# A change to a kernel

A Trainium2 kernel in raw Bass. Each change is traced through the code before it is run; then its result is given, and at the end why.

## The inputs

From the reference program:

~~~python
D_MODEL = 1024
BATCH = 1
SEQ = 256
DEPTH = 2
CTX_LEN = 256
GRID_W = 64
CHUNK = 128
BRANCH_W = 512
N_BRANCH = 3
N_HEADS_RWKV = 8
HEAD_DIM_RWKV = BRANCH_W // N_HEADS_RWKV
DECAY_LORA = 64
AAA_LORA = 64
MV_LORA = 32
GATE_LORA = 128
N_HEADS_RET = 4
HEAD_DIM_RET = BRANCH_W // N_HEADS_RET
N_HEADS_HGRN = 4
HEAD_DIM_HGRN = BRANCH_W // N_HEADS_HGRN
D_FF = 4 * D_MODEL
ROPE_BASE = 10000.0
NORM_EPS = 1e-6
RWKV_LN_EPS = 64e-5
L2_EPS = 1e-12
RWKV_SIZES = (BRANCH_W, BRANCH_W, BRANCH_W, DECAY_LORA, DECAY_LORA, AAA_LORA, AAA_LORA, GATE_LORA)
N_RWKV_IN = 3 * BRANCH_W + 2 * DECAY_LORA + 2 * AAA_LORA + GATE_LORA
N_RET_IN = 4 * BRANCH_W
N_HGRN_IN = 5 * BRANCH_W
N_GATE_IN = N_BRANCH * D_MODEL
N_IN = N_RWKV_IN + N_RET_IN + N_HGRN_IN + N_GATE_IN
kernel_name = 'hybrid_rwkv7_retnet_hgrn2_prefix_dit'
~~~

The reference program's inputs, by name, type and shape:

~~~text
x: float32 [1, 256, 1024]
c: float32 [1, 1024]
ctx: float32 [1, 256, 1024]
c_ctx: float32 [1024]
ada_w: float32 [2, 1024, 6144]
ada_b: float32 [2, 6144]
norm1_w: float32 [2, 1024]
norm2_w: float32 [2, 1024]
w_in: float32 [2, 1024, 9600]
rwkv_mu: float32 [2, 1920]
rwkv_w0: float32 [2, 2, 512]
rwkv_w_up: float32 [2, 2, 64, 512]
rwkv_a0: float32 [2, 2, 512]
rwkv_a_up: float32 [2, 2, 64, 512]
rwkv_g_up: float32 [2, 128, 512]
rwkv_k_k: float32 [2, 512]
rwkv_k_a: float32 [2, 512]
rwkv_r_k: float32 [2, 512]
rwkv_lnx_w: float32 [2, 512]
rwkv_lnx_b: float32 [2, 512]
rwkv_v0: float32 [1, 512]
rwkv_v_down: float32 [1, 1024, 32]
rwkv_v_up: float32 [1, 32, 512]
ret_decay: float32 [2, 2, 4]
hgrn_lb: float32 [2, 2, 512]
hgrn_norm_w: float32 [2, 512]
w_branch: float32 [2, 3, 512, 1024]
w_out: float32 [2, 1024, 1024]
mlp_w1: float32 [2, 1024, 4096]
mlp_w2: float32 [2, 4096, 1024]
final_norm_w: float32 [1024]
~~~

## The kernel

This version passes the check below. Parts that the changes do not touch are left out, as marked.

~~~python
import numpy as np
import concourse.bass as bass
import concourse.mybir as mybir
from contextlib import ExitStack
F32 = mybir.dt.float32
F32R = mybir.dt.float32r
U32 = mybir.dt.uint32
ALU = mybir.AluOpType
ACT = mybir.ActivationFunctionType
P = 128
D = 1024
KT = D // P
N = 512
NC = 256
L = 2
BW = 512
NT = BW // P
C = 64
M = N // C
FF = 4 * D
GRID = 64
# ... lines 22 to 28 stand in the diff
K_STRICT, K_INCL, K_LEV = 512, 640, 768
K_HLEV = 1152
# ... lines 31 to 37 left out
PARTS = dict(mu=15, w0=8, a0=8, kk=4, ka=4, rk=4, lnw=4, lnb=4, v0=4, lb=8, hnw=4, n1=8, n2=8, adab=48, dec=8)
# ... lines 39 to 51 left out
RT_A = 11264
RT_CS, RT_LAG, RT_STRIP = 10240, 14336, 16640
RT_QK, RT_V, RT_O, RT_ROT = 19712, 21760, 23808, 25344
RW_D = [4096, 11776]
RW_SCR, RW_KK, RW_SQ, RW_KS, RW_VT = 19456, 21504, 22016, 22528, 23040
RW_RKV, RW_SMALL, RW_W, RW_VD = 23552, 25088, 26624, 28928
(KR, BT, KTI, LT, TT, ABT, MT, AKT, RR, YK, BTT, KTT, WW) = (
    0, 1024, 1536, 2048, 2560, 3072, 3584, 4096, 4608, 5120, 6144, 6656, 7168)
HG_F, HG_Q, HG_K, HG_A, HG_V, HG_T = 6144, 10240, 14336, 18432, 24576, 26624
# ... lines 61 to 75 stand in the diff
    out += [("ret", l, c, j) for c in range(NT) for j in range(3)]
    out += [("small", l, j) for j in range(3 if l == 0 else 4)]
    out += [("rw", l, c, j) for c in range(NT) for j in (1, 0, 2)]
    out += [("hf", l, h, j) for h in range(4) for j in range(4)]
    return out + [("hi", l, q) for q in range(4)]
def split_order(l):
    out = mixer_order(l)
    for f in range(KT):
        out += [("ga", l, f, b) for b in range(3)] + [("br", l, f, 0), ("br", l, f, 2)]
# ... lines 85 to 88 left out
def schedule_slots():
    out = []
    def ada(*place):
        for what in ADA_AT.get(place, ()):
            if what is not None:
                out.extend(("ada", *what, q) for q in range(4))
    for l in range(L):
        ada("start", l)
        for key in split_order(l):
            out.append(key)
            if key[0] == "ret" and key[3] == 1:
                ada("rk", l, key[2])
# ... lines 101 to 108 stand in the diff
        self.sem, self.name, self.log, self.known, self.n = ctx.enter_context(nc.semaphore(name)), name, log, known, 0
    def step(self, key=None, by=1):
        self.n += by
        if key is not None:
            self.also(key)
        return by
    def also(self, key):
        assert key not in self.log, key
        self.log[key] = (self.name, self.n)
    def at(self, *key):
        if self.known is None:
            return 1
        name, n = self.known[key]
        assert name == self.name, (key, name, self.name)
        return n
# ... lines 124 to 126 left out
        self.loaded, self.held, self.where, self.before = loaded, held, {}, []
# ... lines 128 to 130 left out
        self.before = sorted({self.held[i] for i in range(b, b + self.width) if i in self.held}, key=str)
# ... lines 132 to 136 left out
        drained = [self.known[("drained", *key)] for key in self.before]
# ... lines 138 to 141 left out
def build_program(nc, known, wts, wsm, vec, con, rcon, xin, xscr, vscr, out):
    log = {}
    with ExitStack() as ctx:
        place = {}
        def sb(name, shape, dt=F32):
            t = ctx.enter_context(nc.sbuf_tensor(name, shape, dt))
            place[name] = nc.sbuf_base - 4 * int(np.prod(shape[1:]))
            return t
        ring = sb("weight_ring", [P, RING, SLOT])
        high = sb("weights_high", [P, HIGHS, SLOT], F32R)
        hT = sb("normed", [P, KT, N])
        normed_hi = sb("normed_high", [P, KT, N], F32R)
        vfirst = sb("v_first", [P, NT, N])
# ... lines 155 to 162 stand in the diff
        ring_r = same_place("weight_ring", "weight_ring_parts", [P, RING, SLOT])
        hT_r = same_place("normed", "normed_low_part", [P, KT, N])
# ... lines 165 to 178 left out
        mid_filled, out_filled = counter("mid_filled"), counter("out_filled")
        vec_cond, act_cond = counter("vec_cond"), counter("act_cond")
        vec_norm, act_norm = counter("vec_norm"), counter("act_norm")
        vec_ret, act_ret, pool_ret = counter("vec_ret"), counter("act_ret"), counter("pool_ret")
        vec_rwkv, act_rwkv, pool_rwkv = counter("vec_rwkv"), counter("act_rwkv"), counter("pool_rwkv")
# ... lines 184 to 186 left out
        weights = [counter(f"weights_{i}") for i in range(RING)]
        loaded_vectors, loaded_x = counter("loaded_vectors"), counter("loaded_x")
        loaded_constants = counter("loaded_constants")
        loaded_ret_constants, loaded_small_weights = counter("loaded_ret_constants"), counter("loaded_small_weights")
# ... lines 191 to 206 left out
        split_at = {key: i for i, key in enumerate(splits)}
        def wk(off, n=N):
            return work[:, off:off + n]
# ... lines 210 to 226 left out
        def by_blocks(at, other, b, n, within=1):
# ... lines 228 to 230 left out
        def live(l):
            return [(0, 0, NC), (1, NC, N)] if l < L - 1 else [(1, NC, N)]
# ... lines 233 to 238 stand in the diff
        def ada_steps(rows, what):
            if what is None:
# ... lines 241 to 243 left out
        ret_order = [("P", 0), ("R", 0), ("P", 1), ("A", 0), ("R", 1), ("O", 0), ("P", 2), ("A", 1), ("N", 0), ("R", 2),
                     ("O", 1), ("P", 3), ("A", 2), ("N", 1), ("R", 3), ("O", 2), ("A", 3), ("N", 2), ("O", 3), ("N", 3)]
# ... lines 246 to 255 left out
        def _(eng):
            mm = nc.tensor.matmul
            def slot(*key):
                i = slot_at[key]
                eng.wait_ge(weights[i % RING].sem, 16 * (i // RING + 1))
                return ring[:, i % RING, :]
            def split(*key):
                i, n = slot_at[key], split_at[key]
                eng.wait_ge(vec_split.sem, vec_split.at("weights split", n))
# ... lines 265 to 304 left out
            def tile_sum(rhs, key, n):
# ... lines 306 to 308 left out
                mm(ps[:, 0:n], ones, rhs, start=True, stop=True).then_inc(dense_filled.sem, dense_filled.step(key))
# ... lines 310 to 323 left out
            def norm(l, which):
# ... lines 325 to 331 left out
                mm(ps[:, 0:t1 - t0], ones, work[:, TN + 2560:TN + 2560 + t1 - t0], start=True, stop=True).then_inc(
                    out_filled.sem, out_filled.step(("squares summed", l, which)))
            rows = []
            def modulation(*place):
                for what in ADA_AT.get(place, ()):
                    finished = ada_steps(rows, what)
                    if what is not None:
# ... lines 339 to 350 stand in the diff
                        ps = outb.fill("ada columns", *before)
                        for free in outb.freed():
                            eng.wait_ge(*free)
                        for j in range(4):
                            last = mm(ps[:, 2 * j:2 * j + 2], wk(ROWS2 + P * j, P), kcol(K_SEL, 2), start=True, stop=True)
                        last.then_inc(out_filled.sem, out_filled.step(("ada columns", *before)))
            eng.wait_ge(loaded_vectors.sem, loaded_vectors.at("vectors"))
            eng.wait_ge(act_cond.sem, act_cond.at("cond silu"))
            for l in range(L):
                lo, w, m0 = first_query(l)
                modulation("start", l)
                if l == 0:
                    norm(l, 1)
                for q in range(4):
                    tokens_out("rv", split("rv", l, q), l, q, range(4), True)
                for what, c in ret_order:
                    qk = RT_QK + 1024 * (c % 2)
                    A = RT_A + 1536 * (c % 2)
# ... lines 369 to 373 left out
                    if what == "A":
                        eng.wait_ge(vec_ret.sem, vec_ret.at("roped", l, c))
# ... lines 376 to 394 left out
                        eng.wait_ge(vec_ret.sem, vec_ret.at("drained", "rA", l, c, 2))
                        eng.wait_ge(act_ret.sem, act_ret.at("drained", "rv tile", l, 3))
# ... lines 397 to 431 left out
                        eng.wait_ge(act_rwkv.sem, act_rwkv.at("drained", "small", l, 3))
# ... lines 433 to 480 left out
                        eng.wait_ge(act_rwkv.sem, act_rwkv.at("drained", "vT", l, c))
# ... lines 482 to 490 left out
                                eng.wait_ge(vec_rwkv.sem, vec_rwkv.at("drained", "l1", l, c, d))
                            else:
                                eng.wait_ge(vec_rwkv.sem, vec_rwkv.at("drained", "dT", l, c, d, j - 1))
# ... lines 494 to 499 left out
                            eng.wait_ge(act_rwkv.sem, act_rwkv.at("drained", "Z", l, c, d, j))
                            if j > 1:
                                eng.wait_ge(vec_rwkv.sem, vec_rwkv.at("drained", "dR", l, c, d, j - 1))
# ... lines 503 to 515 left out
                        eng.wait_ge(vec_rwkv.sem, vec_rwkv.at("drained", "dR", l, c, d, 5))
# ... lines 517 to 522 left out
                        eng.wait_ge(act_rwkv.sem, act_rwkv.at("drained", "uk", l, c, d))
# ... lines 524 to 541 left out
                                    eng.wait_ge(vec_rwkv.sem, vec_rwkv.at("S", l, c, d, i))
                                if i == 1:
                                    eng.wait_ge(vec_rwkv.sem, vec_rwkv.at("drained", "pt", l, c, d))
# ... lines 545 to 559 left out
                                eng.wait_ge(vec_rwkv.sem, vec_rwkv.at("S", l, c, d, i))
# ... lines 561 to 564 left out
                                eng.wait_ge(vec_rwkv.sem, vec_rwkv.at("drained", "rr", l, c, d))
# ... lines 566 to 577 left out
                                last.then_inc(out_filled.sem, out_filled.step(("O", l, c, d)))
# ... lines 579 to 625 left out
                def hout(h):
                    eng.wait_ge(act_hgrn.sem, act_hgrn.at("drained", "hl", l, h, 7))
                    eng.wait_ge(act_hgrn.sem, act_hgrn.at("drained", "hl", l, h, 8))
                    if h == 0:
                        eng.wait_ge(act_hgrn.sem, act_hgrn.at("drained", "hi tile", l, 3))
# ... lines 631 to 633 left out
                    A = HG_A + 1536 * h
# ... lines 635 to 653 left out
                for h in range(4):
# ... lines 655 to 658 left out
                    mm(ps[:, 0:w], ones, wk(HG_T + 512 + 512 * (h % 2))[:, lo:N], start=True, stop=True).then_inc(
                        mid_filled.sem, mid_filled.step(("hN", l, h)))
                t0, t1 = rspan(l)
                eng.wait_ge(act_hgrn.sem, act_hgrn.at("drained", "hf", l, 3, 3))
                for f in range(KT):
                    for b in range(3):
                        gate = split("ga", l, f, b)
                        ps = dense.fill("ga", l, f, b)
                        for free in dense.freed():
                            eng.wait_ge(*free)
# ... lines 669 to 676 stand in the diff
                        ps = dense.fill("br", l, f, b)
                        for free in dense.freed():
# ... lines 679 to 719 left out
        def _(eng):
            tt, ts, stt, cp = (nc.vector.tensor_tensor, nc.vector.tensor_scalar, nc.vector.scalar_tensor_tensor,
# ... lines 722 to 731 left out
                        vec_hgrn.sem, vec_hgrn.step(("drained", "hd", l, h) if half else None))
# ... lines 733 to 786 left out
            def weights_low(upto):
                while split_low[0] < upto:
                    n = split_low[0]
                    split_low[0] += 1
                    i = slot_at[splits[n]]
                    o = slice(0, slot_size(splits[n]))
                    eng.wait_ge(weights[i % RING].sem, 16 * (i // RING + 1))
                    eng.wait_ge(act_split.sem, act_split.at("weights high", n))
                    tt(ring_r[:, i % RING, o], ring[:, i % RING, o], high[:, n % HIGHS, o].bitcast(F32), ALU.subtract).then_inc(
# ... lines 796 to 802 stand in the diff
            t = [dcol(D_TMP + 8 * i, 8) for i in range(4)]
            tt(t[0], lbs[0], lbs[1], ALU.max).then_inc(vec_cond.sem, vec_cond.step())
# ... lines 805 to 810 left out
            tt(t[3], t[1], t[2], ALU.add).then_inc(vec_cond.sem, vec_cond.step())
# ... lines 812 to 818 left out
            tt(t[3], t[1], t[2], ALU.add).then_inc(vec_cond.sem, vec_cond.step())
# ... lines 820 to 824 left out
            ts(dcol(D_OML, 16), dcol(D_LOW, 16), -1.0, 1.0, ALU.mult, ALU.add).then_inc(vec_cond.sem, vec_cond.step())
            eng.wait_ge(vec_cond.sem, vec_cond.n)
            rows = []
            def modulation(*place):
                for what in ADA_AT.get(place, ()):
                    for l_, a in ada_steps(rows, what):
                        eng.wait_ge(out_filled.sem, out_filled.at("ada columns", l_, a))
                        ps = outb.get("ada columns", l_, a)[:, 0:8].rearrange("p (j s) -> p j s", s=2)
                        bias = pcol(l_, "adab", 4 * a, 4).rearrange("p (j s) -> p j s", s=1).broadcast_to([P, 4, 2])
                        tt(mods[l_][:, 4 * a:4 * a + 4, :], ps, bias, ALU.add).then_inc(vec_cond.sem, vec_cond.step(("drained", "ada columns", l_, a)))
                        eng.wait_ge(vec_cond.sem, vec_cond.n)
            def norm_scale(l, dst, sc, w):
                wb = pcol(l, w, 0, 8).rearrange("p (j s) -> p j s", s=1).broadcast_to([P, 8, 2])
                stt(dcol(dst, 16).rearrange("p (j s) -> p j s", s=2), mods[l][:, sc:sc + 8, :], 1.0, wb,
                    ALU.add, ALU.mult).then_inc(vec_cond.sem, vec_cond.step(("norm scale", l, w)))
                eng.wait_ge(vec_cond.sem, vec_cond.n)
            eng.wait_ge(loaded_constants.sem, loaded_constants.at("constants"))
            for l in range(L):
                lo, w, m0 = first_query(l)
                modulation("start", l)
                norm_scale(l, D_WS1, 8, "n1")
                ts(dcol(D_HMU, 15), pcol(l, "mu", 0, 15), 0.5, None, ALU.mult).then_inc(vec_cond.sem, vec_cond.step())
                eng.wait_ge(vec_cond.sem, vec_cond.n)
                ts(dcol(D_QMU, 15), pcol(l, "mu", 0, 15), 0.25, None, ALU.mult).then_inc(vec_cond.sem, vec_cond.step())
                eng.wait_ge(vec_cond.sem, vec_cond.n)
                ts(dcol(D_OMU, 15), pcol(l, "mu", 0, 15), -1.0, 1.0, ALU.mult, ALU.add).then_inc(vec_cond.sem, vec_cond.step())
                eng.wait_ge(vec_cond.sem, vec_cond.n)
                ts(dcol(D_OMKA, 4), pcol(l, "ka", 0, 4), -1.0, 1.0, ALU.mult, ALU.add).then_inc(vec_cond.sem, vec_cond.step())
                eng.wait_ge(vec_cond.sem, vec_cond.n)
                eng.wait_ge(act_cond.sem, act_cond.at("ret decay exp", l))
                ts(dcol(D_LG, 8), dcol(D_LG, 8), -1.0, None, ALU.mult).then_inc(vec_cond.sem, vec_cond.step(("vectors derived", l)))
# ... lines 856 to 858 left out
                        add_squares(l, 1, k)
# ... lines 860 to 876 stand in the diff
                    if what == "P":
# ... lines 878 to 883 stand in the diff
                            rot, x_ = wk(RT_ROT + 1024 * (c % 2) + 512 * i)[:, t0:N], wk(qk + 512 * i)[:, t0:N]
                            tt(rot, rot, wk(RT_CS + 512)[:, t0:N], ALU.mult).then_inc(vec_ret.sem, vec_ret.step())
                            eng.wait_ge(vec_ret.sem, vec_ret.n)
                            tt(x_, x_, wk(RT_CS)[:, t0:N], ALU.mult).then_inc(vec_ret.sem, vec_ret.step())
# ... lines 888 to 894 stand in the diff
                            if lo == 0:
                                eng.wait_ge(mid_filled.sem, mid_filled.at("rA", l, c, i))
                                ps = mid.get("rA", l, c, i)
                                tt(wk(A + 512 * i, 256), ps[:, 0:256], wk(S + 128 - 128 * i, 256), ALU.mult).then_inc(vec_ret.sem, vec_ret.step())
                                eng.wait_ge(vec_ret.sem, vec_ret.n)
# ... lines 900 to 903 left out
                            tt(wk(A + 512 * i + 256, 256), ps, wk(S + 384 + 128 - 128 * i, 256),
                                        ALU.mult).then_inc(vec_ret.sem, vec_ret.step())
                            if lo == 0:
                                vec_ret.also(("drained", "rA", l, c, i))
                            elif i == 1:
                                vec_ret.also(("drained", "rA", l, c, 0))
                            eng.wait_ge(vec_ret.sem, vec_ret.n)
                        eng.wait_ge(mid_filled.sem, mid_filled.at("rA", l, c, 2))
                        ps = mid.get("rA", l, c, 2)
                        for i in range(2):
                            tt(wk(A + 1024 + 256 * i, 256), ps[:, 256 * i:256 * i + 256],
                                        wk(S + 128 - 128 * i, 256), ALU.mult).then_inc(vec_ret.sem, vec_ret.step(("drained", "rA", l, c, 2) if i else None))
                            eng.wait_ge(vec_ret.sem, vec_ret.n)
                    if what == "O":
                        eng.wait_ge(out_filled.sem, out_filled.at("rO", l, c))
                        cp(wk(RT_O)[:, lo:N], outb.get("rO", l, c)[:, lo:N]).then_inc(vec_ret.sem, vec_ret.step(("drained", "rO", l, c)))
                        eng.wait_ge(vec_ret.sem, vec_ret.n)
                    if what == "N":
                        eng.wait_ge(act_ret.sem, act_ret.at("ret rms", l, c))
                        tt(wk(RT_O)[:, lo:N], wk(RT_O)[:, lo:N], wk(RT_O + 1024)[:, lo:N], ALU.mult).then_inc(vec_ret.sem, vec_ret.step())
                        eng.wait_ge(vec_ret.sem, vec_ret.n)
                        eng.wait_ge(act_ret.sem, act_ret.at("drained", "rg", l, c))
                        y = wk(Y[YR] + 512 * c)[:, lo:N]
                        tt(y, y, wk(RT_O)[:, lo:N], ALU.mult).then_inc(vec_ret.sem, vec_ret.step(("ret y", l, c)))
                        eng.wait_ge(vec_ret.sem, vec_ret.n)
                def mix(i, dst, key):
# ... lines 930 to 934 left out
                    tt(sides.rearrange("p (r t) -> p r t", t=GRID), grid[:, 1:5, 0:64], grid[:, 1:5, 2:66], ALU.add).then_inc(
# ... lines 936 to 938 left out
                    stt(dst[:, NC:N], sides, dcol(D_QMU + i), dst[:, NC:N], ALU.mult, ALU.add).then_inc(vec_rwkv.sem, vec_rwkv.step())
                    eng.wait_ge(vec_rwkv.sem, vec_rwkv.n)
                    eng.wait_ge(pool_rwkv.sem, pool_rwkv.at("neighbours", l, i))
                    if ctx:
                        stt(dst[:, 0:NC], wk(raw + 654, NC), dcol(D_HMU + i), dst[:, 0:NC], ALU.mult, ALU.add).then_inc(vec_rwkv.sem, vec_rwkv.step())
                        eng.wait_ge(vec_rwkv.sem, vec_rwkv.n)
                    stt(dst[:, NC:N], wk(raw + 654 + NC, NC), dcol(D_QMU + i), dst[:, NC:N], ALU.mult, ALU.add).then_inc(vec_rwkv.sem, vec_rwkv.step(key))
                    eng.wait_ge(vec_rwkv.sem, vec_rwkv.n)
                eng.wait_ge(x_saved.sem, x_saved.at("x saved", l))
# ... lines 948 to 956 stand in the diff
                    def decay_sums(d):
# ... lines 958 to 961 left out
                        nc.vector.tensor_tensor_scan(G, msk, sg, 0.0, ALU.mult, ALU.add).then_inc(vec_rwkv.sem, vec_rwkv.step(("decay sums", l, c, d)))
                        eng.wait_ge(vec_rwkv.sem, vec_rwkv.n)
                    mix(4 + c, k, ("mixed", l, 4 + c))
                    ts(wk(RW_KK), k, pcol(l, "kk", c), None, ALU.mult).then_inc(vec_rwkv.sem, vec_rwkv.step(("kk raw", l, c)))
# ... lines 966 to 968 left out
                    for d in range(2):
                        B = RW_D[d]
                        eng.wait_ge(act_rwkv.sem, act_rwkv.at("a sigmoid", l, c, d))
                        ts(wk(B + KTI), wk(B + BT), pcol(l, "ka", c), dcol(D_OMKA + c), ALU.mult, ALU.add).then_inc(vec_rwkv.sem, vec_rwkv.step(("a read", l, c, d)))
# ... lines 973 to 977 left out
                    tt(ks, wk(RW_D[0] + KTI)[:, lo:N], wk(RW_D[1] + KTI)[:, lo:N], ALU.add).then_inc(vec_rwkv.sem, vec_rwkv.step())
# ... lines 979 to 986 left out
                    eng.wait_ge(act_rwkv.sem, act_rwkv.at("kk rms", l, c))
                    tt(wk(RW_KK), wk(RW_KK), wk(RW_SQ), ALU.mult).then_inc(vec_rwkv.sem, vec_rwkv.step(("kk ready", l, c)))
# ... lines 989 to 1000 left out
                    def values():
# ... lines 1002 to 1028 left out
                        tt(chunks(B + ABT, m0=m0), ps[:, m0:, 64:128], over_chunks(kcol(K_INCL + 64 * d, 64), 64, m0), ALU.mult).then_inc(vec_rwkv.sem, vec_rwkv.step(("drained", "gb", l, c, d)))
# ... lines 1030 to 1038 left out
                        tt(chunks(B + AKT, m0=m0), ps[:, m0:, 64:128], over_chunks(kcol(K_INCL + 64 * d, 64), 64, m0), ALU.mult).then_inc(vec_rwkv.sem, vec_rwkv.step(("drained", "gk", l, c, d)))
# ... lines 1040 to 1048 left out
                                    ALU.subtract).then_inc(vec_rwkv.sem, vec_rwkv.step(("drained", "l1", l, c, d)))
# ... lines 1050 to 1057 left out
                                tt(wk(B + o), wk(B + o), mid.get(n, l, c, d, j), ALU.subtract).then_inc(vec_rwkv.sem, vec_rwkv.step(("drained", n, l, c, d, j)))
                                eng.wait_ge(vec_rwkv.sem, vec_rwkv.n)
                        if j == 2:
                            stt(ks, ks, pcol(l, "rk", c), r[:, lo:N], ALU.mult, ALU.mult).then_inc(vec_rwkv.sem, vec_rwkv.step(("bonus terms", l, c)))
# ... lines 1062 to 1073 left out
                                    ALU.add).then_inc(vec_rwkv.sem, vec_rwkv.step(("drained", "pt", l, c, d)))
# ... lines 1075 to 1082 left out
                                        work[:, B + WW + e:B + WW + e + 1], None, ALU.mult).then_inc(vec_rwkv.sem, vec_rwkv.step(("S", l, c, d, i + 1)))
                            eng.wait_ge(vec_rwkv.sem, vec_rwkv.n)
                            vec_rwkv.also(("drained", "dS", l, c, d, i))
                    eng.wait_ge(out_filled.sem, out_filled.at("O", l, c, 0))
                    cp(wk(RW_SCR)[:, lo:N], outb.get("O", l, c, 0)[:, lo:N]).then_inc(vec_rwkv.sem, vec_rwkv.step(("drained", "O", l, c, 0)))
                    eng.wait_ge(vec_rwkv.sem, vec_rwkv.n)
                    eng.wait_ge(out_filled.sem, out_filled.at("O", l, c, 1))
                    tt(wk(RW_SCR)[:, lo:N], wk(RW_SCR)[:, lo:N], outb.get("O", l, c, 1)[:, lo:N], ALU.add).then_inc(vec_rwkv.sem, vec_rwkv.step(("drained", "O", l, c, 1)))
# ... lines 1091 to 1105 left out
                    eng.wait_ge(big_filled.sem, big_filled.at("gate", l, c))
                    tt(wk(Y[0] + 512 * c)[:, lo:N], wk(RW_SCR)[:, lo:N], big.get("gate", l, c)[:, 0:w], ALU.mult).then_inc(vec_rwkv.sem, vec_rwkv.step(("drained", "gate", l, c)))
# ... lines 1108 to 1143 left out
                weights_low(split_at["hi", l, 3] + HIGHS + 1)
# ... lines 1145 to 1155 left out
                        hgrn_tail(l, h - 1)
                hgrn_tail(l, 3)
# ... lines 1158 to 1164 stand in the diff
                    tt(merged_lo[:, f, t0:t1], wk(MG + 512 * f)[:, t0:t1], merged_hi[:, f, t0:t1].bitcast(F32), ALU.subtract).then_inc(
                        vec_merge.sem, vec_merge.step(("merged split", l, f)))
                    eng.wait_ge(vec_merge.sem, vec_merge.n)
                for f in range(KT):
                    mg = wk(MG + 512 * f)[:, t0:t1]
                    weights_low(split_at["ga", l, f, 2] + HIGHS)
                    for b in range(3):
                        eng.wait_ge(dense_filled.sem, dense_filled.at("br", l, f, b))
                        eng.wait_ge(act_merge.sem, act_merge.at("drained", "ga", l, f, b))
# ... lines 1174 to 1177 left out
                        if b:
                            tt(mg, mg, o, ALU.add).then_inc(vec_merge.sem, vec_merge.step(("merged", l, f) if b == 2 else None))
                            eng.wait_ge(vec_merge.sem, vec_merge.n)
                        weights_low(split_at["ga", l, f, 2] + HIGHS + b)
# ... lines 1182 to 1204 left out
                            vec_mlp.sem, vec_mlp.step(("drained", "m1", l, f)))
# ... lines 1206 to 1219 left out
        def _(eng):
# ... lines 1221 to 1224 left out
            eng.dma_start(kc[:, :], con).then_inc(loaded_constants.sem, loaded_constants.step(("constants",), 16))
# ... lines 1226 to 1231 left out
            def weights_high(upto):
                while split_high[0] < upto:
                    n = split_high[0]
                    split_high[0] += 1
                    i = slot_at[splits[n]]
                    o = slice(0, slot_size(splits[n]))
                    eng.wait_ge(weights[i % RING].sem, 16 * (i // RING + 1))
                    if n >= HIGHS:
                        done = filled_by(splits[n - HIGHS])
                        eng.wait_ge(done.sem, done.at(*last_use(splits[n - HIGHS])))
                    act(high[:, n % HIGHS, o], ring[:, i % RING, o], ACT.Copy).then_inc(
                        act_split.sem, act_split.step(("weights high", n)))
                    eng.wait_ge(act_split.sem, act_split.n)
# ... lines 1245 to 1255 left out
                        eng.wait_ge(vec_merge.sem, vec_merge.at("drained", "ot", l, k))
# ... lines 1257 to 1259 left out
                        eng.wait_ge(vec_mlp.sem, vec_mlp.at("drained", "m2", before, k))
# ... lines 1261 to 1285 left out
            def modulation(*place):
                for what in ADA_AT.get(place, ()):
                    if what is not None:
                        eng.wait_ge(mid_filled.sem, mid_filled.at("ada", *what))
                        if rows:
                            eng.wait_ge(out_filled.sem, out_filled.at("ada columns", *rows[-1]))
                        rows.append(what)
                        act(wk(ROWS2), mid.get("ada", *what), ACT.Copy).then_inc(
                            act_cond.sem, act_cond.step(("drained", "ada", *what)))
                        eng.wait_ge(act_cond.sem, act_cond.n)
# ... lines 1296 to 1304 left out
            eng.wait_ge(loaded_constants.sem, loaded_constants.at("constants"))
            for l in range(L):
                lo, w, m0 = first_query(l)
                act(dcol(D_LG, 8), pcol(l, "dec", 0, 8), ACT.Exp).then_inc(act_cond.sem, act_cond.step(("ret decay exp", l)))
# ... lines 1309 to 1317 left out
                eng.dma_start(wk(RT_CS, 1024), rcon[:, 0:1024]).then_inc(loaded_ret_constants.sem, loaded_ret_constants.step(None, 16))
                eng.dma_start(wk(RT_LAG, 2304), rcon[:, 1024:NRC]).then_inc(loaded_ret_constants.sem, loaded_ret_constants.step(("ret constants", l), 16))
                weights_high(split_at["ret", l, 0, 1] + 1)
                eng.wait_ge(dense_filled.sem, dense_filled.at("rv", l, 3))
                for i in range(4):
                    act(wk(RT_V + 512 * i), dense.get("rv tile", l, i), ACT.Copy).then_inc(act_ret.sem, act_ret.step(("drained", "rv tile", l, i)))
                    eng.wait_ge(act_ret.sem, act_ret.n)
                for what, c in ret_order:
                    qk = RT_QK + 1024 * (c % 2)
                    if what == "P":
                        for i, n in enumerate(("rq", "rk")):
                            eng.wait_ge(dense_filled.sem, dense_filled.at(n, l, c))
                            t0 = lo if n == "rq" else 0
                            if c >= 2:
                                eng.wait_ge(vec_ret.sem, vec_ret.at("roped", l, c - 2))
                                eng.wait_ge(mid_filled.sem, mid_filled.at("rA", l, c - 2, 2))
                            act(wk(qk + 512 * i)[:, t0:N], dense.get(n, l, c)[:, 0:N - t0], ACT.Copy).then_inc(act_ret.sem, act_ret.step())
                            eng.wait_ge(act_ret.sem, act_ret.n)
                            for to, at, o in halves_swapped(c, i):
# ... lines 1337 to 1343 stand in the diff
                            for h in range(4):
                                S, E = RT_STRIP + 768 * h, RT_A + 768 * h
                                act(wk(S, 384), wk(RT_LAG, 384), ACT.Exp, scale=lg(0, h)).then_inc(act_ret.sem, act_ret.step())
                                eng.wait_ge(act_ret.sem, act_ret.n)
                                act(wk(E, 384), wk(RT_LAG + 384, 384), ACT.Exp, scale=lg(1, h)).then_inc(act_ret.sem, act_ret.step())
                                eng.wait_ge(act_ret.sem, act_ret.n)
                                act(wk(S + 384, 384), wk(RT_LAG + 1536, 384), ACT.Exp, scale=lg(0, h)).then_inc(act_ret.sem, act_ret.step())
                                eng.wait_ge(act_ret.sem, act_ret.n)
                                act(wk(E + 384, 384), wk(RT_LAG + 1920, 384), ACT.Exp, scale=lg(1, h)).then_inc(act_ret.sem, act_ret.step(("strip exps", l, h)))
                                eng.wait_ge(act_ret.sem, act_ret.n)
                        modulation("rk", l, c)
                        eng.wait_ge(dense_filled.sem, dense_filled.at("rg", l, c))
# ... lines 1356 to 1367 stand in the diff
                    t0 = 0 if wants_context(l, i) else lo
                    latent = ps[:, NC - t0:N - t0].rearrange("p (r t) -> p r t", t=GRID)
# ... lines 1370 to 1377 left out
                    act_rwkv.also(("own part", l, i))
# ... lines 1379 to 1381 left out
                eng.wait_ge(pool_rwkv.sem, pool_rwkv.at("pads rwkv", l, -1))
# ... lines 1383 to 1394 stand in the diff
                eng.wait_ge(vec_rwkv.sem, vec_rwkv.at("mixed", l, 14))
                act(wk(RW_SMALL + 1024)[:, lo:N], wk(RW_SMALL + 1024)[:, lo:N], ACT.Sigmoid).then_inc(act_rwkv.sem, act_rwkv.step(("small ready", l)))
                eng.wait_ge(act_rwkv.sem, act_rwkv.n)
                for c in range(NT):
                    if c > 0:
                        eng.wait_ge(pool_rwkv.sem, pool_rwkv.at("pads rwkv", l, c - 1))
                    def low_rank(d):
# ... lines 1402 to 1405 left out
                        act_rwkv.also(("decay sigmoid", l, c, d))
# ... lines 1407 to 1409 left out
                        act_rwkv.also(("a sigmoid", l, c, d))
# ... lines 1411 to 1426 left out
                    eng.wait_ge(big_filled.sem, big_filled.at("kk norm", l, c))
# ... lines 1428 to 1441 left out
                            act(dst, mid.get(n, l, c, d).rearrange("p (m t) -> p m t", t=64), ACT.Copy).then_inc(act_rwkv.sem, act_rwkv.step(("drained", n, l, c, d)))
# ... lines 1443 to 1451 left out
                                     ACT.Copy).then_inc(act_rwkv.sem, act_rwkv.step(("drained", "mv", l, c, d)))
                        eng.wait_ge(act_rwkv.sem, act_rwkv.n)
                    for j in range(1, 6):
# ... lines 1455 to 1459 left out
                        if j in (1, 3):
                            modulation(f"level{j}", l, c)
                        if j > 3:
                            weights_high(split_at["rw", l, c, 2] + j - 2)
# ... lines 1464 to 1468 left out
                    weights_high(split_at["rw", l, c, 2] + 4)
                    eng.wait_ge(big_filled.sem, big_filled.at("var", l, c))
# ... lines 1471 to 1477 stand in the diff
                    if what == "P" and i == 1 and h[0] == 4:
                        weights_high(split_at["hi", l, h[1]] + HIGHS + 1)
# ... lines 1480 to 1484 left out
                    elif what == "P" and i == 1:
# ... lines 1486 to 1501 left out
                        elif dd == 2:
# ... lines 1503 to 1506 left out
                            act_hgrn.also(("hq silu", l, h))
# ... lines 1508 to 1511 left out
                        weights_high(split_at["hf", l, h, dd] + HIGHS + 1)
                    elif what == "S" and i < 8:
                        j = i
                        if j < 7:
# ... lines 1516 to 1518 left out
                                eng.wait_ge(mid_filled.sem, mid_filled.at("hl", l, h, j - 2))
# ... lines 1520 to 1525 stand in the diff
                                by_blocks(HG_K + 512 * h + lo, 2048 + b, b, w), ACT.Copy).then_inc(
                                    act_hgrn.sem, act_hgrn.step(("level keys", l, h, j)))
                            eng.wait_ge(act_hgrn.sem, act_hgrn.n)
                    elif what == "S":
                        j = i - 1
                        A = HG_A + 1536 * h
                        eng.wait_ge(mid_filled.sem, mid_filled.at("hl", l, h, j))
                        ps = mid.get("hl", l, h, j)
                        if j == 7:
                            for i, o in enumerate((128, 512, 1152, 1280)):
                                if i < lo // P:
                                    continue
                                act(wk(A + o, P), ps[:, P * i:P * i + P], ACT.Copy).then_inc(act_hgrn.sem, act_hgrn.step(("drained", "hl", l, h, 7) if i == 3 else None))
                                eng.wait_ge(act_hgrn.sem, act_hgrn.n)
                        else:
                            for i in range(2):
                                act(wk(A + 512 * i + 256, 256), ps[:, 256 * i:256 * i + 256], ACT.Copy).then_inc(act_hgrn.sem, act_hgrn.step(("drained", "hl", l, h, 8) if i else None))
# ... lines 1543 to 1558 left out
                for f in range(KT):
                    for b in range(3):
                        i = 3 * f + b
                        eng.wait_ge(dense_filled.sem, dense_filled.at("ga", l, f, b))
                        if i >= 3:
                            eng.wait_ge(vec_merge.sem, vec_merge.at("drained", "br", l, (i - 3) // 3, (i - 3) % 3))
                        act(work[:, MG_T + 512 * (i % 3):MG_T + 512 * (i % 3) + n],
                                     dense.get("ga", l, f, b)[:, 0:n], ACT.Sigmoid).then_inc(act_merge.sem, act_merge.step(("drained", "ga", l, f, b)))
                        eng.wait_ge(act_merge.sem, act_merge.n)
                        if i == 3 * KT - 1:
# ... lines 1569 to 1576 stand in the diff
                    weights_high(split_at["br", l, f, 2] + HIGHS)
                merged_high(KT - 1)
# ... lines 1579 to 1599 left out
        def _(eng):
            tt = nc.gpsimd.tensor_tensor
            eng.wait_ge(loaded_constants.sem, loaded_constants.at("constants"))
            for l in range(L):
# ... lines 1604 to 1621 left out
                def neighbours(i):
                    eng.wait_ge(act_rwkv.sem, act_rwkv.at("raw", l, i))
                    S = RW_SCR + 654
# ... lines 1625 to 1716 left out
        def _(eng):
            for i, key in enumerate(slots):
# ... lines 1719 to 1723 left out
                eng.dma_start(ring[:, i % RING, 0:n], wts[i][:, 0:n]).then_inc(weights[i % RING].sem, weights[i % RING].step(None, 16))
# ... lines 1725 to 1730 left out
    return log
def slot_size(key):
# ... lines 1733 to 1739 stand in the diff
def wsm_up(work, wcol):
    return work[0:32, RW_W + 1792 + wcol.start:RW_W + 1792 + wcol.stop]
def HG_Q_of(dd, h):
    return HG_Q + 2048 * (1 - dd) + 512 * h
def hgrn_order():
    out = []
    for n in range(20):
        for half in range(2):
            out.append(("P", divmod(n, 4), half))
            at = 2 * n + half
            out += [("S", h, at - 8 * (h + 1)) for h in range(4) if 0 <= at - 8 * (h + 1) <= 9]
    return out + [("S", 3, 8), ("O", 0, 0), ("S", 3, 9)] + [("O", h, 0) for h in range(1, 4)]
def ident64(kc):
    return kc[:, K_ID2:K_ID2 + C].rearrange("p (a t) -> p a t", a=1).broadcast_to([P, M, C])
def scores_diag(work, h):
    A = HG_A + 1536 * h
# ... lines 1756 to 1758 left out
def constants():
# ... lines 1760 to 1787 left out
def lay_out(inp):
# ... lines 1789 to 1792 left out
    rw = np.cumsum([0, BW, BW, BW, 128, 128, 128])
# ... lines 1794 to 1828 left out
    small = np.zeros((L, P, 2304), np.float32)
# ... lines 1830 to 1849 left out
    cond = np.stack([inp["c_ctx"], inp["c"][0]])
# ... lines 1851 to 1874 left out
~~~

## The check

Each version is built for the chip and then run in the instruction-level simulator with its race detector on. The run must end, and the outputs must be finite and agree with the reference within bounds. A version can fail by a data race, a semaphore race, a deadlock, NaN or inf, wrong values, a read of memory that it has not written, or a refusal by the build. The simulator fills memory that was never written with NaN and refuses most reads of bytes that still belong to an earlier tile.

## Change 1, to the kernel above

~~~diff
--- before.py
+++ after.py
@@ -22,7 +22,7 @@
 ROWS = (N - NC) // GRID
 SLOT = KT * P
 RING = 6
-HIGHS = 3
+HIGHS = 4
 AHEAD = 3
 DECAY = float(np.exp(-0.5))
 K_ID, K_ONE, K_BONE = 0, 128, 256
@@ -61,15 +61,15 @@
 GATE_HI, MG_HI, MG, Y_HI, MG_T = 6144, 10240, 14336, 18432, 24576
 HID_HI, HID_LO, NORMED_HI, HID_T = 0, 10240, 14336, 18432
 WORK = 29440
+COND = RW_W + 1536
 ROWS2 = 28928
 ADA_AT = {
     ("start", 0): [(0, 0), (0, 1), (0, 2), (0, 3), None],
-    ("rk", 0, 0): [(0, 4)], ("rk", 0, 1): [(0, 5)], ("rk", 0, 2): [(0, 6)],
-    ("kk", 0, 0): [(0, 7)], ("values", 0, 0): [(0, 8)], ("level1", 0, 0): [(0, 9)], ("level3", 0, 0): [(0, 10)],
-    ("kk", 0, 1): [(0, 11)], ("values", 0, 1): [(1, 0)], ("level1", 0, 1): [(1, 1)], ("level3", 0, 1): [(1, 2)],
-    ("kk", 0, 2): [(1, 3)], ("values", 0, 2): [(1, 4)], ("level1", 0, 2): [(1, 5)], ("level3", 0, 2): [(1, 6)],
-    ("kk", 0, 3): [(1, 7)], ("values", 0, 3): [(1, 8)], ("level1", 0, 3): [(1, 9)], ("level3", 0, 3): [(1, 10)],
-    ("out", 0): [(1, 11), None],
+    ("rk", 0, 0): [(0, 4)], ("rk", 0, 1): [(0, 5)], ("rk", 0, 2): [(0, 6)], ("rk", 0, 3): [(0, 7)],
+    ("kk", 0, 0): [(0, 8)], ("values", 0, 0): [(0, 9)], ("level1", 0, 0): [(0, 10)], ("level3", 0, 0): [(0, 11)],
+    ("kk", 0, 1): [(1, 0)], ("values", 0, 1): [(1, 1)], ("level1", 0, 1): [(1, 2)], ("level3", 0, 1): [(1, 3)],
+    ("kk", 0, 2): [(1, 4)], ("values", 0, 2): [(1, 5)], ("level1", 0, 2): [(1, 6)], ("level3", 0, 2): [(1, 7)],
+    ("kk", 0, 3): [(1, 8)], ("values", 0, 3): [(1, 9)], ("level1", 0, 3): [(1, 10)], ("level3", 0, 3): [(1, 11), None],
 }
 def mixer_order(l):
     out = [("rv", l, q) for q in range(4)]
@@ -101,8 +101,6 @@
             if key[0] == "rw" and key[3] == 2:
                 for name in ("kk", "values", "level1", "level3"):
                     ada(name, l, key[2])
-            if key == ("ga", l, 0, 2):
-                ada("out", l)
     return out
 class Steps:
     def __init__(self, ctx, nc, name, log, known):
@@ -155,8 +153,8 @@
         kc = sb("constants", [P, NCONST])
         par = sb("vectors", [P, NPAR])
         der = sb("derived", [P, NDER])
-        cond = sb("condition_columns", [P, KT * 32])
         work = sb("work", [P, WORK])
+        cond = work[:, COND:COND + 32 * KT]
         psum = ctx.enter_context(nc.psum_tensor("psum", [P, 4096], F32))
         def same_place(of, name, shape, at=0):
             return nc.alloc_sbuf_tensor_at(name, shape, F32R, offset=place[of] + 4 * at)
@@ -233,6 +231,8 @@
         def rspan(l):
             s = live(l)
             return s[0][1], s[-1][2]
+        def ahead(l):
+            return HIGHS if l == 0 else HIGHS + 1
         def first_query(l):
             lo = rspan(l)[0]
             return lo, N - lo, lo // C
@@ -339,12 +339,14 @@
                         ps = mid.fill("ada", *what)
                         for free in mid.freed():
                             eng.wait_ge(*free)
-                        s = [slot("ada", *what, q) for q in range(4)]
-                        for k in range(KT):
-                            g = 32 * (k % 4)
-                            last = mm(ps[g:g + 32, :], cond[:, 32 * k:32 * k + 32], s[k // 2][:, BW * (k % 2):BW * (k % 2) + BW],
-                                      start=(k < 4), stop=(k >= 4))
-                        last.then_inc(mid_filled.sem, mid_filled.step(("ada", *what)))
+                        for q in range(4):
+                            s = slot("ada", *what, q)
+                            for k in (2 * q, 2 * q + 1):
+                                g = 32 * (k % 4)
+                                last = mm(ps[g:g + 32, :], cond[:, 32 * k:32 * k + 32], s[:, BW * (k % 2):BW * (k % 2) + BW],
+                                          start=(k < 4), stop=(k >= 4))
+                            last.then_inc(mid_filled.sem, mid_filled.step(("ada", *what, q)))
+                        mid_filled.also(("ada", *what))
                     for before in finished:
                         eng.wait_ge(loaded_constants.sem, loaded_constants.at("constants"))
                         eng.wait_ge(act_cond.sem, act_cond.at("drained", "ada", *before))
@@ -669,8 +671,6 @@
                         for k in range(KT):
                             last = rounded(ps[:, 0:w], gate, (normed_hi[:, k, t0:t1], hT_r[:, k, t0:t1]), k, k == 0, k == KT - 1)
                         last.then_inc(dense_filled.sem, dense_filled.step(("ga", l, f, b)))
-                    if f == 0:
-                        modulation("out", l)
                     for b in range(3):
                         if b != 1:
                             branch = split("br", l, f, b)
@@ -796,7 +796,7 @@
                         vec_split.sem, vec_split.step(("weights split", n)))
                     eng.wait_ge(vec_split.sem, vec_split.n)
             split_low = [0]
-            nc.vector.memset(cond[:, :], 0.0).then_inc(vec_cond.sem, vec_cond.step(("columns clear",)))
+            nc.vector.memset(cond, 0.0).then_inc(vec_cond.sem, vec_cond.step(("columns clear",)))
             eng.wait_ge(vec_cond.sem, vec_cond.n)
             eng.wait_ge(loaded_vectors.sem, loaded_vectors.at("vectors"))
             lbs = [pcol(l, "lb", 0, 8) for l in range(L)]
@@ -860,17 +860,6 @@
                 weights_low(split_at["rv", l, 2])
                 tail(l, 1)
                 weights_low(split_at["ret", l, 0, 1] + 1)
-                for h in range(4):
-                    S = RT_STRIP + 768 * h
-                    eng.wait_ge(act_ret.sem, act_ret.at("strip exps", l, h))
-                    tt(wk(S, 384), wk(S, 384), wk(RT_LAG + 768, 384), ALU.mult).then_inc(vec_ret.sem, vec_ret.step())
-                    eng.wait_ge(vec_ret.sem, vec_ret.n)
-                    tt(wk(RT_A + 768 * h, 384), wk(RT_A + 768 * h, 384), wk(RT_LAG + 1152, 384), ALU.mult).then_inc(vec_ret.sem, vec_ret.step())
-                    eng.wait_ge(vec_ret.sem, vec_ret.n)
-                    tt(wk(S, 768), wk(S, 768), wk(RT_A + 768 * h, 768), ALU.add).then_inc(vec_ret.sem, vec_ret.step())
-                    eng.wait_ge(vec_ret.sem, vec_ret.n)
-                    ts(wk(S, 768), wk(S, 768), float(P) ** -0.5, None, ALU.mult).then_inc(vec_ret.sem, vec_ret.step(("strip", l, h)))
-                    eng.wait_ge(vec_ret.sem, vec_ret.n)
                 for what, c in ret_order:
                     qk = RT_QK + 1024 * (c % 2)
                     A = RT_A + 1536 * (c % 2)
@@ -878,6 +867,8 @@
                         weights_low(split_at["ret", l, c, 2] + 1)
                         modulation("rk", l, c)
                     if what == "R":
+                        if c == 0:
+                            eng.wait_ge(loaded_ret_constants.sem, loaded_ret_constants.at("ret constants", l))
                         for i, n in enumerate(("rq", "rk")):
                             eng.wait_ge(act_ret.sem, act_ret.at("drained", n, l, c))
                             t0 = lo if n == "rq" else 0
@@ -888,7 +879,19 @@
                             eng.wait_ge(vec_ret.sem, vec_ret.n)
                             tt(x_, x_, rot, ALU.add).then_inc(vec_ret.sem, vec_ret.step(("roped", l, c) if i else None))
                             eng.wait_ge(vec_ret.sem, vec_ret.n)
-                            weights_low(split_at["ret", l, c, i] + HIGHS + 1)
+                            weights_low(split_at["ret", l, c, i] + ahead(l))
+                    if (what, c) == ("A", 0):
+                        for h in range(4):
+                            S = RT_STRIP + 768 * h
+                            eng.wait_ge(act_ret.sem, act_ret.at("strip exps", l, h))
+                            tt(wk(S, 384), wk(S, 384), wk(RT_LAG + 768, 384), ALU.mult).then_inc(vec_ret.sem, vec_ret.step())
+                            eng.wait_ge(vec_ret.sem, vec_ret.n)
+                            tt(wk(RT_A + 768 * h, 384), wk(RT_A + 768 * h, 384), wk(RT_LAG + 1152, 384), ALU.mult).then_inc(vec_ret.sem, vec_ret.step())
+                            eng.wait_ge(vec_ret.sem, vec_ret.n)
+                            tt(wk(S, 768), wk(S, 768), wk(RT_A + 768 * h, 768), ALU.add).then_inc(vec_ret.sem, vec_ret.step())
+                            eng.wait_ge(vec_ret.sem, vec_ret.n)
+                            ts(wk(S, 768), wk(S, 768), float(P) ** -0.5, None, ALU.mult).then_inc(vec_ret.sem, vec_ret.step(("strip", l, h)))
+                            eng.wait_ge(vec_ret.sem, vec_ret.n)
                     if what == "A":
                         S = RT_STRIP + 768 * c
                         for i in range(2):
@@ -948,9 +951,9 @@
                 weights_low(split_at["small", l, 2] + 1)
                 for j in range(3):
                     mix(12 + j, wk(RW_SMALL + 512 * j), ("mixed", l, 12 + j))
-                    weights_low(split_at["small", l, j] + HIGHS + 1)
+                    weights_low(min(split_at["small", l, j] + HIGHS, split_at["rw", l, 0, 2]) + 1)
                 if l > 0:
-                    weights_low(split_at["small", l, 3] + HIGHS + 1)
+                    weights_low(min(split_at["small", l, 3] + HIGHS, split_at["rw", l, 0, 2]) + 1)
                 for c in range(NT):
                     r, k = wk(RW_RKV), wk(RW_RKV + 512)
                     vv = vfirst[:, c, :] if l == 0 else wk(RW_RKV + 1024)
@@ -1158,7 +1161,6 @@
                 for b in range(3):
                     for k in range(NT):
                         branch_low(b, k)
-                modulation("out", l)
                 norm_scale(l, D_WS2, 32, "n2")
                 def merged_low(f):
                     eng.wait_ge(act_merge.sem, act_merge.at("merged high", l, f))
@@ -1337,7 +1339,7 @@
                                 act(work[to, o + t0:o + N], dense.get(n, l, c)[at, 0:N - t0], ACT.Copy).then_inc(
                                     act_ret.sem, act_ret.step(("drained", n, l, c) if to.start else None))
                                 eng.wait_ge(act_ret.sem, act_ret.n)
-                            weights_high(split_at["ret", l, c, i] + HIGHS + 1)
+                            weights_high(split_at["ret", l, c, i] + ahead(l))
                         if c == 0:
                             eng.wait_ge(loaded_ret_constants.sem, loaded_ret_constants.at("ret constants", l))
                             lg = lambda dd, h: dcol(D_LG + 4 * dd + h)
@@ -1356,12 +1358,13 @@
                         act(wk(Y[YR] + 512 * c)[:, lo:N], dense.get("rg", l, c)[:, 0:w], ACT.Silu).then_inc(act_ret.sem, act_ret.step(("drained", "rg", l, c)))
                         tables(LOG_EXP)
                         eng.wait_ge(act_ret.sem, act_ret.n)
-                        weights_high(split_at["ret", l, c, 2] + HIGHS + 1)
+                        weights_high(split_at["ret", l, c, 2] + ahead(l))
                     if what == "N":
                         eng.wait_ge(dense_filled.sem, dense_filled.at("rN", l, c))
                         rsqrt(act_ret, wk(RT_O + 1024)[:, lo:N], dense.get("rN", l, c)[:, 0:w], 1.0 / P, "rms", ("ret rms", l, c), ("drained", "rN", l, c))
                 eng.wait_ge(vec_ret.sem, vec_ret.at("ret y", l, 3))
-                eng.dma_start(wk(RW_W, 2304), wsm[l]).then_inc(loaded_small_weights.sem, loaded_small_weights.step(("small weights", l), 16))
+                n = 1536 if l == 0 else 2304
+                eng.dma_start(wk(RW_W, n), wsm[l][:, 0:n]).then_inc(loaded_small_weights.sem, loaded_small_weights.step(("small weights", l), 16))
                 def raw(i, dst, ps, key):
                     if i != 12:
                         eng.wait_ge(vec_rwkv.sem, vec_rwkv.at("mixed", l, last_mixed[0]))
@@ -1383,12 +1386,12 @@
                 for j in range(3):
                     eng.wait_ge(big_filled.sem, big_filled.at("small", l, j))
                     raw(12 + j, wk(RW_SMALL + 512 * j), big.get("small", l, j), ("drained", "small", l, j))
-                    weights_high(split_at["small", l, j] + HIGHS + 1)
+                    weights_high(min(split_at["small", l, j] + HIGHS, split_at["rw", l, 0, 2]) + 1)
                 if l > 0:
                     eng.wait_ge(big_filled.sem, big_filled.at("small", l, 3))
                     act(work[0:32, RW_VD:RW_VD + N], big.get("small", l, 3)[0:32, :], ACT.Copy).then_inc(act_rwkv.sem, act_rwkv.step(("drained", "small", l, 3)))
                     eng.wait_ge(act_rwkv.sem, act_rwkv.n)
-                    weights_high(split_at["small", l, 3] + HIGHS + 1)
+                    weights_high(min(split_at["small", l, 3] + HIGHS, split_at["rw", l, 0, 2]) + 1)
                 eng.wait_ge(vec_rwkv.sem, vec_rwkv.at("mixed", l, 12))
                 act(wk(RW_SMALL), wk(RW_SMALL), ACT.Tanh).then_inc(act_rwkv.sem, act_rwkv.step())
                 eng.wait_ge(act_rwkv.sem, act_rwkv.n)
@@ -1471,7 +1474,7 @@
                     rsqrt(act_rwkv, wk(RW_SCR + 1024)[:, lo:N], big.get("var", l, c)[:, 0:w], 1.0 / 64, "ln", ("rwkv rms", l, c),
                           ("drained", "var", l, c))
                     tables(SIGMOID)
-                eng.wait_ge(vec_rwkv.sem, vec_rwkv.at("drained", "gate", l, 3))
+                eng.wait_ge(vec_rwkv.sem, vec_rwkv.at("drained", "O", l, 3, 1))
                 if l == 0:
                     eng.dma_start(vscr, vfirst[:, :, :]).then_inc(v_saved.sem, v_saved.step(("v first saved",), 16))
                 for what, h, i in hgrn_order():
@@ -1520,6 +1523,8 @@
                             elif h > 1:
                                 eng.wait_ge(mid_filled.sem, mid_filled.at("hl", l, h - 2, 6 - j))
                             b = 1 << j
+                            if h == 0 and j == 0:
+                                eng.wait_ge(vec_rwkv.sem, vec_rwkv.at("drained", "gate", l, 3))
                             if l == 0 and h == 0 and j == 0:
                                 eng.wait_ge(v_saved.sem, v_saved.at("v first saved"))
                             act(key_mix[:, h % 2, j % 2, lo:N].rearrange("p (n s b) -> p n s b", s=2, b=b),
@@ -1569,8 +1574,6 @@
                             tables(LOG_EXP)
                             eng.dma_start(work[:, X:X + KT * N], xscr).then_inc(x_back.sem, x_back.step(("x back", l), 16))
                         weights_high(split_at["ga", l, f, b] + HIGHS)
-                    if f == 0:
-                        modulation("out", l)
                     weights_high(split_at["br", l, f, 2] + HIGHS - 1)
                     if f > 0:
                         merged_high(f - 1)
@@ -1733,7 +1736,7 @@
     return NT * P if key[0] == "br" and key[3] == 2 else SLOT
 def last_use(key):
     kind, l, *i = key
-    return {"ada": lambda: ("ada", l, i[0]), "ret": lambda: (("rq", "rk", "rg")[i[1]], l, i[0]), "rv": lambda: ("rv", l, *i),
+    return {"ada": lambda: ("ada", l, *i), "ret": lambda: (("rq", "rk", "rg")[i[1]], l, i[0]), "rv": lambda: ("rv", l, *i),
             "small": lambda: ("small", l, *i), "rw": lambda: ("rkv", l, *i), "hi": lambda: ("hi", l, *i),
             "hf": lambda: ("hf", l, *i), "ga": lambda: ("ga", l, *i), "br": lambda: ("br", l, i[0], i[1] or 1),
             "out": lambda: ("ot", l, *i), "m1": lambda: ("m1", l, *i), "m2": lambda: ("m2", l, *i)}[kind]()
~~~

### Trace

1. The diff in order.
 - `HIGHS` 3 to 4: `high` becomes [128, 4, 1024], +4096 B per partition; every `split_at[...] + HIGHS` moves.
 - `COND = RW_W + 1536`, so `cond` is work columns 28160..28416 and its own 1024 B tensor goes.
 - `ADA_AT`: ("rk", 0, 3) gains (0, 7), later entries move one place earlier, and "out" goes. `schedule_slots` drops its "out" call. The weight slots are renumbered.
 - `ahead(l)`: 4 for layer 0, 5 for layer 1.
 - TensorE ada: one `mid_filled` increment per quarter q; `last_use` becomes per quarter.
 - The "out" modulations are removed on TensorE, VectorE and ScalarE.
 - VectorE: `memset(cond, 0.0)`; the strip block moves from before `ret_order` to ("A", 0); R0 gains a wait on the ret constants.
 - The `small` prefetch is capped at ("rw", l, 0, 2).
 - The small weights DMA has 1536 columns in layer 0.
 - The gate-drained wait of layer start moves into the hgrn level 0 branch.

2. Space. Growth is 4096 - 1024 = 3072 B. Known tensors: ring 24576, high 16384, hT 16384, normed_hi 16384, vfirst 8192, work 117760, together 199680 B. The Trainium skill (SBUF) gives about 208 KiB usable, 212992 B. The widths of constants, vectors and derived are left out, so the total cannot be formed.

3. Does anything write `cond` while ada matmuls still read it? Retention rotation ends at 25344 + 1024 + 1024 = 27392. The layer 0 DMA ends at 26624 + 1536 = 28160, exactly where `cond` starts. `ROWS2` starts at 28928. The last ada is ("level3", 0, 3), inside layer 0. The layer 1 DMA of 2304 columns covers `cond` only afterwards. The norm's `TN` is left out. No overlap shows in the printed regions.

4. Per-quarter ada. `last.then_inc(mid_filled.sem, mid_filled.step(("ada", *what, q)))` follows k = 2q + 1. The skill's TensorE page says matmuls complete in program order, so the increment also covers k = 2q. `mid_filled.also(("ada", *what))` gives the whole row the value of q = 3, which ScalarE waits for. `last_use` names ("ada", l, a, q), the same tuple. The start/stop flags are unchanged. This closes.

5. Strips and R0. R0 reads `RT_CS`; the new wait is on "ret constants", the second of two increments of 16 on one semaphore, so the full count stands for both DMAs. The strip block reads `RT_A + 768 * h` before VectorE's own A0 writes there, and R0 and P1 write only rotation and query/key columns. This closes.

6. Slots of layer 0 with the new table. Start ada: 0..15 (4 rows of 4). rv: 16..19. Each ret group is j0, j1, four ada, j2, seven slots: c = 0 is 20, 21, 22-25, 26; c = 1 is 27, 28, 29-32, 33; c = 2 is 34, 35, 36-39, 40. For c = 3 the new entry fires through `if key[0] == "ret" and key[3] == 1`: 41, 42, 43-46, 47. Before the change ret(3, 2) was slot 43. Split indices: rv 0..3, ret(c, j) = 4 + 3c + j, so ret(3, 0) = 13 and ret(3, 2) = 15.

7. Does the prefetch at the end of each P on ScalarE still find its slot? The line is `weights_high(split_at["ret", l, c, 2] + ahead(l))`, with `ahead` 4.
 - c = 0: upto 10, n = 9, slot 33, same ring place as slot 27 (ret(1, 0), rq of c = 1). TensorE reaches rq1 in P1, after VectorE's R0 does low n = 7. Of ScalarE, R0 needs only work that precedes this point. It proceeds.
 - c = 1: upto 14 - 0 needs care: ret(1, 2) is index 9, so upto is 13 and n = 12, slot 40, same place as slot 34 (rq2). TensorE's P2 follows A0, R1, O0. Low n = 10 comes in VectorE's R1, `split_at["ret", l, c, i] + ahead(l)` = 7 + 4 = 11. VectorE reaches R1 through P0, R0, P1, A0; A0 now needs "strip exps", which ScalarE posted in P0. It proceeds.

8. The same for c = 2. ret(2, 2) is index 12, upto 16, so n = 15, slot 47. `eng.wait_ge(weights[i % RING].sem, 16 * (i // RING + 1))` is place 47 % 6 = 5, value 16 * 8 = 128. Loads of place 5 are slots 5, 11, 17, 23, 29, 35, 41, 47, so the eighth load is needed. It replaces slot 41, ret(3, 0), whose last use is ("rq", 0, 3). The exact DMA wait line is left out, but overwriting slot 41 sooner would destroy weights not yet used.

9. Can TensorE do rq3 while ScalarE stands there? rq3 needs split n = 13, through `eng.wait_ge(vec_split.sem, vec_split.at("weights split", n))`. VectorE's low splits before that: R1 with i = 1 goes upto 8 + 4 = 12; P2 goes upto `split_at["ret", l, c, 2] + 1` = 13, so n = 12 is last. Low n = 13 first comes in R2, 10 + 4 = 14.

10. Where does R2 stand? `ret_order` has ("P", 2), ("A", 1), ("N", 0), ("R", 2). VectorE in N0 executes `eng.wait_ge(act_ret.sem, act_ret.at("ret rms", l, c))` with c = 0. ScalarE posts "ret rms" for c = 0 in its own N0, the `rsqrt(act_ret, ...)` under `if what == "N"`, which follows the whole of its P2. ScalarE's P2 is still inside `weights_high` for n = 15.
 The ring is therefore: ScalarE P2 waits for slot 47; slot 47 waits for rq3 on TensorE; rq3 waits for low n = 13; that low split follows VectorE N0; N0 waits for ScalarE N0; ScalarE N0 follows ScalarE P2.

11. Could n = 15 or low n = 13 have been done earlier? ScalarE calls in P2 are upto 14 (n = 13) after rq2, upto 15 (n = 14, slot 42 against slot 36, an ada quarter) after rk2, and then 16. The printed VectorE A, O and N branches hold no `weights_low`; four lines inside A (900 to 903) are left out, and they sit in the score-tile choice. The four-deep `high` does not help, since n = 15 needs only n = 11 released there; the ring of 6 is what blocks. In the old numbering slot 43 replaced slot 37, an ada quarter done in P2, so this chain did not exist.

12. Remaining places. The `small` cap stops before the 16 ada slots that follow ("rw", 0, 0, 2). Layer 1 has no ada slots, so n = x + 4 replaces slot x - 2, already used. The moved gate wait stands before the first `key_mix` write; its aliasing is left out. All of this lies after retention of layer 0.

13. Weighing: the cycle of steps 8 to 10 is built from fixed program orders and is met on every schedule, in the first layer's third retention projection, before any later doubt could show. The forecast is a stop with ScalarE waiting for slot 47, VectorE for "ret rms" and TensorE for a low split.

Verdict before the run: it deadlocks (chance of passing: 4 in 100).

### Result

The version deadlocked.

~~~text
DeadlockException: Deadlock detected!
simulate(): machine quiescent with 6 timeline(s) still parked — deadlock:
  Core 0: DVE waits for ACT, ACT waits for SP, SP waits for PE, PE waits for DVE.
  Core 0: DVE is stuck at I-18733 (TensorTensor, kernel.py:926): act_ret (Sem112) is 41 and must be >= 43. ACT I-24509 (Activation, kernel.py:1230) would add 1, but comes 3 instructions after I-24505, where ACT is stuck; 70 more instructions would add to it.
  Core 0: ACT is stuck at I-24505 (EventSemaphore, just before kernel.py:1244): weights_5 (Sem130) is 112 and must be >= 128. SP I-29859 (DMACopy, kernel.py:1727) would add 16, but SP is stuck at it; 62 more instructions would add to it.
  Core 0: SP is stuck at I-29859 (DMACopy, kernel.py:1727): dense_filled (Sem102) is 14 and must be >= 15. PE I-603 (Matmult, kernel.py:270) would add 1, but comes 24 instructions after I-579, where PE is stuck; 305 more instructions would add to it.
  Core 0: PE is stuck at I-579 (EventSemaphore, just before kernel.py:268): vec_split (Sem103) is 13 and must be >= 14. DVE I-18747 (TensorTensor, kernel.py:795) would add 1, but comes 8 instructions after I-18733, where DVE is stuck; 313 more instructions would add to it.
  Core 0: PL is stuck at I-28604 (EventSemaphore, just before kernel.py:1620): vec_ret (Sem111) is 41 and must be >= 50. DVE I-18733 (TensorTensor, kernel.py:926) would add 1, but DVE is stuck at it; 102 more instructions would add to it.
~~~

## Trying a fix

Steps 8 to 10 hold. ACT waits for `weights_5` 112 to reach 128, SP for `dense_filled` 14 to reach 15, PE for `vec_split` 13 to reach 14, and DVE for `act_ret` 41 to reach 43. Pool, at `vec_ret` 41 of 50, only waits behind DVE.

~~~diff
--- before.py
+++ after.py
@@ -1359,5 +1359,5 @@
                         tables(LOG_EXP)
                         eng.wait_ge(act_ret.sem, act_ret.n)
-                        weights_high(split_at["ret", l, c, 2] + ahead(l))
+                        weights_high(split_at["ret", l, c, 2] + ahead(l) - (l == 0 and c == 2))
                     if what == "N":
                         eng.wait_ge(dense_filled.sem, dense_filled.at("rN", l, c))
~~~

ScalarE now leaves P2 at bound 15, so N0 posts and R2 supplies low parts 13 and 14. Index 15 is split in P3 after the `rq` copy, before VectorE needs it there, and index 16 then waits only for `rk` of c = 3, whose low part exists. Calls for other groups are unchanged. Later risks remain: the `cond` alias beside left-out scratch, the moved gate wait, and the deeper `HIGHS` prefetch in merge and MLP. Chance of passing: 77 in 100.

The patched version passed the check.

The run confirms the cap: the check passes with the other hunks in place, not run on a chip. It cures the cycle and gives up one early high split, index 15, which moves from P2 to P3 in layer 0; `HIGHS = 4` and the new `ADA_AT` stay. The same call at c = 0 and 1 also replaces the next group's `rq`, and is safe there as R0 and R1 precede N0. The moved waits passed together, none tested alone.

## Why change 1 failed

A refill of a ring place needs the last use of its old occupant, and each engine runs its program in order. So a prefetch may only wait for a use that needs nothing from the same engine's later program. The kernel before the change asked for the same n = 15 at this point, but slot 43 replaced 37, an ada quarter used in P2. A chip would hang too (not run): the Trainium skill on debugging hangs lists unsatisfiable semaphore waits.

The trace in hindsight. Steps 8 to 10 decided it, and they hold.

Step 1 is false in "every `split_at[...] + HIGHS` moves" for the retention calls of layer 0: their offset was 3 + 1 and is now `ahead(l)`, 4, so their bounds stay. It is also false in "The gate-drained wait of layer start": it stood before the `vscr` store that precedes `for what, h, i in hgrn_order():`, where a wait on ("drained", "O", l, 3, 1) replaces it. Step 7 is false in "upto 14 - 0": 9 + 4 = 13, which its own sentence then gives. Step 5 is false in "R0 and P1 write only rotation and query/key columns": ScalarE's P1 also writes `Y[YR]`, `ROWS2` and `high`, which did not decide the run.

Step 8 rested on the left-out DMA wait; SP stuck on dense_filled settles it. Step 11 rested on four left-out lines of A; the vec_split count settles that no earlier low split 13 exists. The patched version settles the open space total by its build, and the norm's `TN` and the `key_mix` aliasing for the simulator only.

To carry over. When a change inserts, removes or moves entries in a shared weight ring, or alters how far a prefetch runs ahead, recompute for each prefetch which slot it overwrites, and check that the old slot's last use does not depend on work the prefetching engine does later.
